# A change to a kernel

A Trainium2 kernel in raw Bass. Each change is traced through the code before it is run; then its result is given, and at the end why.

## The inputs

From the reference program:

~~~python
D_MODEL = 1024
BATCH = 1
SEQ = 512
DEPTH = 1
GRID_W = 64
CTX_LEN = 256
N_Q_HEADS = 8
N_KV_HEADS = 2
HEAD_DIM = 64
GROUP = N_Q_HEADS // N_KV_HEADS
ATTN_DIM = N_Q_HEADS * HEAD_DIM
KV_DIM = N_KV_HEADS * HEAD_DIM
CONV_DIM = D_MODEL - ATTN_DIM
MIX_DIM = ATTN_DIM + CONV_DIM
CONV_K = 3
OFF_K = ATTN_DIM
OFF_V = OFF_K + KV_DIM
OFF_B = OFF_V + KV_DIM
OFF_C = OFF_B + CONV_DIM
OFF_U = OFF_C + CONV_DIM
MIX_IN_DIM = OFF_U + CONV_DIM
D_FF = 2816
N_MOD = 9
ROPE_THETA = 10000.0
Q_BLOCK = 128
ATTN_SCALE = HEAD_DIM ** -0.5
EPS = 1e-6
CHUNK = 64
N_META = 16
DN_HEADS = 8
DN_DK = 128
DN_DV = 256
DN_CONV = 4
DN_QK = DN_HEADS * DN_DK
DN_V = DN_HEADS * DN_DV
SB_HEADS = 8
SB_DH = 128
SB_W = SB_HEADS * SB_DH
SB_BLOCK = 128
D_FF_2 = -(-8 * D_MODEL // (3 * 256)) * 256
PROJ_WIDTH = 2 * DN_QK + 2 * DN_V + 2 * DN_HEADS + 3 * SB_W + 2 * D_MODEL
RMS_EPS = 1e-6
L2_EPS = 1e-6
_drawn_inputs = setup_inputs
def setup_inputs(seed=0):
    out = dict(first_inputs(seed))
    for name, value in second_inputs(seed + 1).items():
        if name != "x":
            out[name + "_2"] = value
    return out
def setup_inputs(seed=0):
    import zlib
    import numpy as np
    out = dict(_drawn_inputs(seed))
    spreads = {}
    factors = {'norm_ffn1': 5.793,
     'q_norm': 8.0,
     'k_norm': 8.0,
     'attn_out_norm': 4.316,
     'conv_out_norm': 4.358,
     'norm_ffn2': 6.478,
     'norm_mix_gain_2': 4.062,
     'dn_out_norm_gain_2': 8.0,
     'sb_q_norm_gain_2': 27.492,
     'sb_k_norm_gain_2': 26.957,
     'norm_ffn_gain_2': 12.953}
    for name, (base, spread) in spreads.items():
        noise = np.random.default_rng([zlib.crc32(name.encode()), seed]).standard_normal(out[name].shape)
        drawn = base * np.exp(spread * noise) if base else spread * noise
        out[name] = __import__('jax').numpy.asarray(drawn.astype(out[name].dtype))
    for name, factor in factors.items():
        out[name] = (out[name] * factor).astype(out[name].dtype)
    return out
~~~

## The kernel

This version passes the check below. Parts that the changes do not touch are left out, as marked.

~~~python
from contextlib import ExitStack
import concourse.bass as bass
from concourse import mybir
BASE = 16512
TOP = 229344
P = 128
F32 = mybir.dt.float32
F32R = mybir.dt.float32r
ALU = mybir.AluOpType
ACT = mybir.ActivationFunctionType
AX = mybir.AxisListType
D = 1024
KT = 8
TX = 512
TC = 256
T1 = TX + TC
T2 = 528
NH = 8
FF = 22
# ... lines 20 to 44 left out
SIZES = [P] * 4 + [16]
# ... lines 46 to 71 left out
def delta_order():
    first = products("w_proj", [1 + j for j in range(4)] + [7 + j for j in range(4)] + [5, 6])
# ... lines 74 to 160 left out
DELTA = delta_order()
# ... lines 162 to 170 stand in the diff
    def ada(j):
        plan.extend(("w_ada", 8 * j + i, 8, False) for i in range(8))
# ... lines 173 to 205 left out
    for n, (name, i, nt, parts) in enumerate(plan):
# ... lines 207 to 217 left out
PLAN = unit_plan()
RAW, PARTS = 3, 4
UNIT = {u[:2]: n for n, u in enumerate(PLAN)}
SPLITS = [n for n, u in enumerate(PLAN) if u[3]]
SPLIT = {n: m for m, n in enumerate(SPLITS)}
ADA = {n: a for a, n in enumerate(n for n, u in enumerate(PLAN) if not u[3] and u[1] // 8 not in (2, 3, 4))}
# ... lines 224 to 229 stand in the diff
           (split_of("w_proj", 1), split_of("w_o2", 0))]
LOW = ["pool" if any(a <= m < b for a, b in _POOLED) else "dve" for m in range(len(SPLITS))]
# ... lines 232 to 234 left out
        self.order, self.last, self.held, self.of = list(banks), {}, {}, {}
    def use(self, name, sem, value, keep=False):
        bank = self.order.pop(0)
        self.of[name] = (bank, self.last.get(bank))
        self.last[bank] = (sem, value)
        if keep:
            self.held[name] = bank
        else:
            self.order.append(bank)
# ... lines 244 to 247 left out
class Line:
# ... lines 249 to 252 left out
        self.before = None
        self.table = None
    def wait_ge(self, sem, value):
        if value > self.met.get(sem.name, 0):
            self.met[sem.name] = value
            self.e.wait_ge(sem, value)
    def own(self):
        if self.before is not None:
            self.wait_ge(*self.before)
    def then_inc(self, instruction, sem):
        instruction.then_inc(sem, 1)
        self.sent[sem.name] = self.sent.get(sem.name, 0) + 1
        self.before = (sem, self.sent[sem.name])
# ... lines 266 to 273 left out
    def copy(self, out, in_, sem):
        self.act(out, in_, ACT.Copy, sem)
    def tt(self, out, a, b, op, sem):
        self.own()
        self.then_inc(self.e.tensor_tensor(out, a, b, op), sem)
    def ts(self, out, a, s1, s2, op0, op1, sem):
        self.own()
        if s2 is None:
            self.then_inc(self.e.tensor_scalar(out, a, s1, None, op0), sem)
        else:
            self.then_inc(self.e.tensor_scalar(out, a, s1, s2, op0, op1), sem)
    def stt(self, out, a, s, b, op0, op1, sem):
        self.own()
        self.then_inc(self.e.scalar_tensor_tensor(out=out, in0=a, scalar=s, in1=b, op0=op0, op1=op1), sem)
# ... lines 288 to 290 left out
class Signals:
# ... lines 292 to 310 stand in the diff
        self.q_raw, self.q_sq, self.q_mm, self.q_ln, self.q_v, self.q_exp = (
            new("q_raw"), new("q_sq"), new("q_mm"), new("q_ln"), new("q_v"), new("q_exp"))
# ... lines 313 to 317 left out
        self.conv_in, self.conv_u, self.conv = new("conv_in"), new("conv_u"), new("conv")
        self.dg_dve, self.dg_act, self.gate_turn, self.gate_col = (
# ... lines 320 to 327 stand in the diff
            new("p_pair"), new("p_u"), new("p_turn"), new("p_ut"), new("p_level"))
        self.p_x, self.p_xc, self.p_um, self.p_us = new("p_x"), new("p_xc"), new("p_um"), new("p_us")
        self.p_vt, self.p_vs, self.p_qg, self.p_kg = new("p_vt"), new("p_vs"), new("p_qg"), new("p_kg")
        self.s_k, self.s_r, self.s_v, self.s_vc, self.s_d, self.s_o, self.s_s, self.s_oc = (
            new("s_k"), new("s_r"), new("s_v"), new("s_vc"), new("s_d"), new("s_o"), new("s_s"), new("s_oc"))
        self.n_sq, self.n_mm, self.n_ln, self.n_v, self.n_exp, self.n_step, self.n_z, self.n_hi, self.n_lo = (
# ... lines 334 to 342 stand in the diff
        self.pv, self.oc, self.oc_hi, self.oc_lo, self.sb_branch = (
            new("pv"), new("oc"), new("oc_hi"), new("oc_lo"), new("sb_branch"))
        self.sig, self.gated = new("sig"), new("gated")
        self.mix_add, self.final, self.o2_add = new("mix_add"), new("final"), new("o2_add")
class Mem:
    def __init__(self, nc, at):
        self.nc, self.at = nc, at
    def put(self, name, shape, dt=F32):
        n = 4
        for d in shape[1:]:
            n *= d
        t = self.nc.alloc_sbuf_tensor_at(name, shape, dt, offset=self.at)
        self.at += (n + 31) // 32 * 32
        assert self.at <= TOP, (name, self.at - TOP)
        return t
class Tiles:
    def __init__(self, nc):
        mem = Mem(nc, BASE)
        self.small = mem.put("small", [P, NSMALL])
        self.const = mem.put("const", [P, NCONST])
        self.raw = [mem.put(f"w_raw{i}", [P, 8, P]) for i in range(RAW)]
        self.hi = [mem.put(f"w_hi{i}", [P, 8, P], F32R) for i in range(PARTS)]
        self.lo = [mem.put(f"w_lo{i}", [P, 8, P], F32R) for i in range(PARTS)]
        self.M = mem.put("M", [P, 9, KT, 2])
        self.AM = mem.put("AM", [P, 3, KT, 2])
        self.GM = mem.put("GM", [P, 2, KT, 2])
        self.sc = mem.put("sc", [P, 16])
        self.pick = mem.put("pick", [P, 4])
        low = mem.at
        high = low + 2 * 4 * TX * 4 + 512
        mem = Mem(nc, high)
        self.xh = mem.put("x1h", [P, KT, T1], F32R)
        self.xl = mem.put("x1l", [P, KT, T1], F32R)
        after_xn = mem.at
        self.X = mem.put("X", [P, KT, T1])
# ... lines 378 to 383 stand in the diff
        self.row = mem.put("row", [2, 2, 512])
        t = Mem(nc, low)
# ... lines 386 to 388 left out
        self.const1 = mem.put("const1", [P, NCONST1])
# ... lines 390 to 432 left out
        self.S = mem.put("S", [P, 2 * P])
# ... lines 434 to 441 left out
        mem.at = self.fs_at
# ... lines 443 to 456 left out
    def c1(self, name):
        a, n = CONST1[name]
        return self.const1[:, a:a + n]
ADD_AT, ADD_PER = [0, 48, 72], [2, 1, 1]
SQUARES = {0: 0, 1: 1, 4: 2, 5: 3, 7: 4}
DIRECT = {2: 0, 3: 4, 6: 8}
MOD_AT, MOD_PER = {0: 0, 1: 16, 2: 32, 3: 40, 4: 48, 6: 56}, {0: 2, 1: 2, 2: 1, 3: 1, 4: 1, 6: 1}
DMM = {2: 0, 3: 3, 6: 6}
US = [0, 3, 6, 9, 11, 13, 14]
XC = [0, 2, 4, 6, 7, 8, 9]
# ... lines 467 to 473 stand in the diff
RAW_AT = {u: n + 1 for n, u in enumerate(ev[2] for ev in DELTA + STICK
# ... lines 475 to 479 left out
class Banks:
    def __init__(self, s):
# ... lines 482 to 489 stand in the diff
        r.use(("ada", 5, 1), s.ada_row, 12)
        r.use(("adaturn", 5), s.ada_m, 6)
# ... lines 492 to 556 left out
    def ada(self, r, s, j):
        r.use(("ada", j, 0), s.ada_row, 2 * j + 1)
        r.use(("ada", j, 1), s.ada_row, 2 * j + 2)
        r.use(("adaturn", j), s.ada_m, j + 1)
# ... lines 561 to 674 left out
def tensor(e, s, t, B, ps):
    w = Line(e)
    cs = t.cs
    def bank_of(name):
        bank, before = B.of[name]
        if before is not None:
            w.wait_ge(*before)
# ... lines 682 to 684 left out
    def quantum(name, i, k, xh, xl, cols, ready=None, first=0):
        m = split_of(name, i)
        nt = PLAN[SPLITS[m]][2]
        hi, lo = t.hi[m % PARTS], t.lo[m % PARTS]
        if k == 0:
            w.wait_ge(s.high, m + 1)
            low_of(m)
        out = pair(ps, bank_of(("p", m)))
        kk = (k + first) % nt
        if ready is not None:
            w.wait_ge(ready[0], ready[2] + kk + 1)
            w.wait_ge(ready[1], ready[2] + kk + 1)
        for j, (c0, n) in enumerate(cols):
            for p, (a, x) in enumerate(((hi, xh), (hi, xl), (lo, xh))):
                ins = e.matmul(out[:, 512 * j:512 * j + n], a[:, kk, :], x[:, kk, c0:c0 + n],
                               start=k == 0 and p == 0, stop=k == nt - 1 and p == 2)
        if k == nt - 1:
            w.then_inc(ins, s.product)
    def product(name, i, xh, xl, cols, ready=None, first=0):
        for k in range(PLAN[UNIT[name, i]][2]):
            quantum(name, i, k, xh, xl, cols, ready, first)
    def ada_units(j, u):
        bank = pair(ps, bank_of(("ada", j, u)))
# ... lines 708 to 715 stand in the diff
            w.then_inc(ins, s.ada)
    def ada_sum(j, u):
# ... lines 718 to 721 left out
            ins = e.matmul(bank[0:2, 0:512], t.pick[:, 2 * v:2 * v + 2], t.ada_acc[:, u, v, :], start=v == 0, stop=v == 1)
# ... lines 723 to 728 stand in the diff
                              cs("ident", 2, 2))
        w.then_inc(ins, s.ada_turn)
    def ada(j):
        ada_units(j, 0)
        ada_units(j, 1)
        ada_turn(j)
    def total(occ, acc, cols):
        out = pair(ps, bank_of(("sum", occ)))
        w.wait_ge(s.const, 16)
        w.wait_ge(s.square_sum, 7 * SQUARES[occ] + 7)
        for j, (c0, n) in enumerate(cols):
            ins = e.matmul(out[:, 512 * j:512 * j + n], cs("ones"), acc[:, c0:c0 + n], start=True, stop=True)
        w.then_inc(ins, s.sum_mm)
    def total_direct(occ, sq, tiles, cols):
# ... lines 743 to 749 left out
    def ffn(n, xh, xl, hh, hl, cols, occ):
# ... lines 751 to 759 stand in the diff
                    ada_turn(ADA_TURNS[f])
                if n == 1 and f == 0:
                    ada_turn(8)
# ... lines 763 to 770 stand in the diff
    ada_units(5, 1)
    ada_turn(5)
    ada_units(6, 0)
    ada_units(6, 1)
    for ev in QKV:
# ... lines 776 to 781 left out
        elif ev[0] == "ones":
            i = ev[1]
            out = pair(ps, bank_of(ev))
            w.wait_ge(s.const1, 16)
# ... lines 786 to 804 left out
    for ev in ATTENTION:
# ... lines 806 to 834 left out
        elif ev[0] == "mm":
            m = split_of("w_mix_in", ev[2])
            if ev[3] == 0:
                w.wait_ge(s.high, m + 1)
# ... lines 839 to 841 left out
            hi, lo = t.hi[m % PARTS], t.lo[m % PARTS]
            for p, (a, x) in enumerate(((hi, t.xh), (hi, t.xl), (lo, t.xh))):
                ins = e.matmul(out, a[:, k, :], x[:, k, 0:TX], start=k == 0 and p == 0, stop=k == KT - 1 and p == 2)
            if k == KT - 1:
                w.then_inc(ins, s.product)
# ... lines 847 to 853 left out
    for k in range(KT):
        m = split_of("w_mix_out", k)
        if k == 0:
            w.wait_ge(s.high, m + 1)
            low_of(m)
            for kk in (4, 5, 6, 7, 0, 1, 2, 3):
                at = 16 + (kk - 4 if kk >= 4 else kk + 4) + 1
                w.wait_ge(s.mod_hi, at)
                w.wait_ge(s.mod_lo, at)
                out = pair(ps, bank_of(("p", m)))
                hi, lo = t.hi[m % PARTS], t.lo[m % PARTS]
# ... lines 865 to 888 left out
        for i, (r, (c0, n)) in enumerate(((0, COLS2[0]), (0, COLS2[1]), (32, COLS2[0]), (32, COLS2[1]))):
# ... lines 890 to 896 left out
        for c0, n, C in WIDE:
# ... lines 898 to 904 left out
    def turn(h):
        UT = t.UT[h % 2]
        for i, (c0, n, C) in enumerate(WIDE):
# ... lines 908 to 914 left out
        for i, (c0, n, C) in enumerate(WIDE[:XC[lv] - XC[lv - 1]]):
# ... lines 916 to 928 left out
        c0, n, C = WIDE[0 if i in (0, 1, 3) else 1]
# ... lines 930 to 937 left out
        for i, (c0, n, C) in enumerate(WIDE[:XC[lv] - XC[lv - 1]]):
# ... lines 939 to 991 left out
        for i, (c0, n) in enumerate(COLS2):
# ... lines 993 to 996 left out
    def l2(h, i, ev):
        w.wait_ge(s.l2_sq, 2 * h + i + 1)
        for j, (c0, n) in enumerate(COLS2):
            bank = ps[:, bank_of((*ev, j)), :]
            w.then_inc(e.matmul(bank[:, 0:n], cs("ones"), t.r[0][:, c0:c0 + n], start=True, stop=True), s.l2_mm)
    def branch(h, k):
# ... lines 1003 to 1009 left out
        hi, lo = t.hi[m % PARTS], t.lo[m % PARTS]
        for j, (c0, n) in enumerate(COLS2):
# ... lines 1012 to 1050 left out
    def head_norm(h, i, ev):
        w.wait_ge(s.k_sq, 2 * h + i + 1)
        for j, (c0, n) in enumerate(COLS2):
            bank = ps[:, bank_of((*ev, j)), :]
            w.then_inc(e.matmul(bank[:, 0:n], cs("ones"), t.sr[2][:, c0:c0 + n], start=True, stop=True), s.k_mm)
    def scores(h, jb):
        n = SIZES[jb]
        w.wait_ge(s.k_norm, 3 * h + 3)
        for i, (c0, wd) in enumerate(SPANS[jb]):
# ... lines 1060 to 1062 left out
    def stick_values(h):
        w.wait_ge(s.k_raw, RAW_AT[49 + 3 * h + 2])
        for i, (c0, n, C) in enumerate(WIDE):
# ... lines 1066 to 1074 left out
        for i, (c0, wd) in enumerate(SPANS[jb]):
# ... lines 1076 to 1086 left out
        for i, (c0, wd) in enumerate(COLS2):
# ... lines 1088 to 1094 left out
    def stick_branch(h, k):
        m = split_of("w_bsb", h)
        if k == 0:
            w.wait_ge(s.high, m + 1)
# ... lines 1099 to 1102 left out
        hi, lo = t.hi[m % PARTS], t.lo[m % PARTS]
        for j, (c0, n) in enumerate(COLS2):
            for p, (a, b) in enumerate(((hi, t.sbh), (hi, t.sbl), (lo, t.sbh))):
                ins = e.matmul(out[:, 512 * j:512 * j + n], a[:, k, :], b[:, 0, c0:c0 + n], start=p == 0, stop=p == 2)
        w.then_inc(ins, s.product)
# ... lines 1108 to 1131 left out
def scalar(e, s, t, B, ps, ins, x_spill, h_spill):
# ... lines 1133 to 1135 left out
    def highs(m, last):
        while split[0] <= min(m + PARTS, last):
            n = split[0]
# ... lines 1139 to 1148 stand in the diff
        else:
            w.wait_ge(s.ada, ADA[UNIT["w_ada", 8 * j + 4 * u + 3]] + 1)
        w.wait_ge(s.ada_turn, j)
        w.copy(t.row[:, u, :], pair(ps, B.of["ada", j, u][0])[0:2, 0:512], s.ada_row)
    def ada_rows(j):
        ada_row(j, 0)
        ada_row(j, 1)
    def square(occ, k, src, acc, sq):
        if k >= 3:
            w.wait_ge(s.square_sum, 7 * SQUARES[occ] + k - 2)
        w.act(acc if k == 0 else sq[k % 2], src, ACT.Square, s.square)
    def square_direct(occ, k, src, sq):
        if k >= 2:
            w.wait_ge(s.dmm, DMM[occ] + k - 1)
# ... lines 1163 to 1171 left out
        w.act(y, tt, ACT.Exp, s.root_exp, scale=-0.5)
    def mod_hi(occ, k, hi, z):
        w.wait_ge(s.mod_ab, MOD_AT[occ] + MOD_PER[occ] * (k + 1))
        w.copy(hi[:, k, :], z[k % 4], s.mod_hi)
    def ffn(n, hh, sl, hf, cols, src, occ, acc, sq, last):
        for p, (f0, nf) in enumerate(FF_PARTS):
            def hidden(f):
                w.wait_ge(s.ff_mul, FF * n + f + 1)
                w.copy(hh[:, f - f0, :], hf[f % 2], s.ff_hi)
            for f in range(f0, f0 + nf):
# ... lines 1182 to 1187 left out
                w.wait_ge(s.product, DONE[m])
                w.wait_ge(s.ff_mul, max(FF * n + f - 1, 0))
                w.act(as_halves(sl[f % 2], cols), halves(pair(ps, B.of["p", m][0]), cols), ACT.Silu, s.ff_silu)
                highs(m, last)
            for k in range(KT):
# ... lines 1193 to 1196 left out
                if p == 2 and occ is not None and k > 0:
                    w.wait_ge(s.ff_add, added(n, p, k - 1))
                    square(occ, k - 1, src[:, k - 1, :], acc, sq)
        if occ is not None:
# ... lines 1201 to 1222 stand in the diff
    e.dma_start(x_spill, t.X[:, :, 0:TX]).then_inc(s.x_out, 16)
    ada_row(5, 0)
# ... lines 1225 to 1232 left out
    w.wait_ge(s.product, end_of("w_out1_2", KT - 1))
    w.wait_ge(s.x_out, 16)
    w.wait_ge(s.mod_ab, 32)
    e.dma_start(t.const1[:], ins["const1"]).then_inc(s.const1, 16)
    last = split_of("w_mix_in", 18)
    for ev in QKV + [("mm", None, 7, 0)]:
        if ev[0] == "mm" and ev[3] == 0:
            i = ev[2]
            if 0 < i < 7:
# ... lines 1242 to 1245 left out
                w.wait_ge(s.product, DONE[m])
# ... lines 1247 to 1252 left out
        elif ev[0] == "ones":
            i = ev[1]
            T = TX if i < 4 else T1
# ... lines 1256 to 1259 left out
        elif ev[0] == "vturn":
            m = split_of("w_mix_in", 6)
            w.wait_ge(s.product, DONE[m])
# ... lines 1263 to 1279 left out
    def conv_in(j):
        i, which = divmod(j, 3)
        m = split_of("w_mix_in", 7 + j)
        w.wait_ge(s.product, DONE[m])
# ... lines 1284 to 1303 left out
    w.wait_ge(s.product, end_of("w_mix_in", 18))
# ... lines 1305 to 1313 left out
    for occ, src in ((2, t.mixc), (3, t.att)):
# ... lines 1315 to 1321 left out
    last = split_of("w_mix_out", KT - 1)
# ... lines 1323 to 1339 left out
    last = split_of("w_out2_2", KT - 1)
# ... lines 1341 to 1351 left out
    last = split_of("w_proj", 88)
# ... lines 1353 to 1388 left out
        for c0, n, C in WIDE:
            w.act(t.DT[0:n, c0:c0 + C, 0:n], t.DT[0:n, c0:c0 + C, 0:n], ACT.Exp, s.p_exp)
        for c0, n, C in WIDE:
            w.act(t.ekd[0:n, c0:c0 + C], t.ekd[0:n, c0:c0 + C], ACT.Exp, s.p_exp)
        w.act(t.gB[:], t.gB[:], ACT.Exp, s.p_exp)
    def turn(h):
        for i, (c0, n, C) in enumerate(WIDE):
# ... lines 1396 to 1398 left out
        for i, (c0, n, C) in enumerate(WIDE[:XC[lv] - XC[lv - 1]]):
# ... lines 1400 to 1420 left out
        for i, (c0, n) in enumerate(COLS2):
# ... lines 1422 to 1441 left out
    def l2(h, i, ev):
        w.wait_ge(s.l2, 2 * h + i)
        for j, (c0, n) in enumerate(COLS2):
# ... lines 1445 to 1463 left out
        if ended is not None and ev[0] in ("mm", "branch", "silu"):
# ... lines 1465 to 1506 left out
    w.wait_ge(s.product, PRODUCT["w_bdn", 2 * NH - 1, 3])
    w.wait_ge(s.n_lo, 2 * NH)
    w.wait_ge(s.branch, KT * NH)
    def square_head(h, i):
        w.wait_ge(s.k_mm, 4 * h + 2 * i)
        w.act(t.sr[2][:], t.Fs[h % 2][:, i, :], ACT.Square, s.k_sq)
    def head_norm(h, i, ev):
        w.wait_ge(s.k_norm, 3 * h + 2 * i)
        for j, (c0, n) in enumerate(COLS2):
            w.wait_ge(s.k_mm, 4 * h + 2 * i + j + 1)
# ... lines 1517 to 1521 left out
        for i, (c0, wd) in enumerate(SPANS[jb]):
# ... lines 1523 to 1531 left out
        for i, (c0, n, C) in enumerate(WIDE):
# ... lines 1533 to 1539 left out
    def weighed(h):
        for i, (c0, n) in enumerate(COLS2):
# ... lines 1542 to 1544 left out
        if h > 0:
            w.wait_ge(s.product, PRODUCT["w_bsb", h - 1, KT - 1])
# ... lines 1547 to 1549 left out
        if ended is not None and ev[0] in ("mm", "branch", "qsq", "ksq"):
# ... lines 1551 to 1580 left out
    last = len(SPLITS) - 1
    w.wait_ge(s.product, end_of("w_proj", 88))
# ... lines 1583 to 1593 left out
def vector(e, s, t, B, ps):
    w = Line(e)
    sm, cs = t.sm, t.cs
    split = [0, 0]
# ... lines 1598 to 1607 stand in the diff
                acc = t.ada_acc[:, u, c, :]
                if k == 0:
# ... lines 1610 to 1612 left out
    def lows(m, last):
        while split[0] <= min(m + PARTS, last):
            n = split[0]
            split[0] += 1
            for at in range(split[1], SPLITS[n]):
                if at in ADA_V:
                    ada_weigh(*divmod(PLAN[at][1], 8))
            split[1] = SPLITS[n]
# ... lines 1621 to 1627 stand in the diff
        ap = pair(ps, B.of["adaturn", j][0])
        w.wait_ge(s.ada_turn, j + 1)
# ... lines 1630 to 1636 stand in the diff
    def root(occ, v, tt, y):
        w.wait_ge(s.root_exp, occ + 1)
# ... lines 1639 to 1641 left out
    def mod_lo(occ, k, lo, hi, z):
        w.wait_ge(s.mod_hi, KT * occ + k + 1)
        w.tt(lo[:, k, :], z, hi[:, k, :].bitcast(F32), ALU.subtract, s.mod_lo)
    def modulate(occ, x, y, groups, i, j, hi, lo, z, beside=None):
        for k in range(KT):
            zk = z[k % 4]
            if k >= 4:
                w.wait_ge(s.mod_hi, KT * occ + k - 3)
# ... lines 1650 to 1656 stand in the diff
            if k:
                mod_lo(occ, k - 1, lo, hi, z[(k - 1) % 4])
            if beside is not None and k == 6:
                beside()
        mod_lo(occ, KT - 1, lo, hi, z[(KT - 1) % 4])
    def gained(occ, x, y, gain, hi, lo, z):
        for k in range(KT):
            if k >= 4:
                w.wait_ge(s.mod_hi, KT * occ + k - 3)
# ... lines 1666 to 1669 left out
    def ffn(n, x, hh, hl, sl, hf, cols, groups, gate, last):
        def gated_product(f, m):
            w.wait_ge(s.product, DONE[m])
            w.wait_ge(s.ff_silu, FF * n + f + 1)
            if f >= 2:
                w.wait_ge(s.ff_hi, FF * n + f - 1)
            w.tt(as_halves(hf[f % 2], cols), as_halves(sl[f % 2], cols), halves(pair(ps, B.of["p", m][0]), cols),
                 ALU.mult, s.ff_mul)
        def hidden(f, f0):
            w.wait_ge(s.ff_hi, FF * n + f + 1)
            w.tt(hl[:, f - f0, :], hf[f % 2], hh[:, f - f0, :].bitcast(F32), ALU.subtract, s.ff_lo)
        def add(k, m):
            w.wait_ge(s.product, DONE[m])
# ... lines 1683 to 1690 left out
        for p, (f0, nf) in enumerate(FF_PARTS):
            for f in range(f0, f0 + nf):
# ... lines 1693 to 1700 left out
                if n == 0:
                    if f - 1 in ADA_TURNS:
# ... lines 1703 to 1712 stand in the diff
                    gated_product(f0 + nf - 1, m - 1)
# ... lines 1714 to 1720 left out
        add(KT - 1, split_of(f"w_out{n + 1}_2", KT - 1))
# ... lines 1722 to 1734 stand in the diff
    root_v(1, D, f[2], COLS1)
# ... lines 1736 to 1739 left out
    w.wait_ge(s.product, end_of("w_out1_2", KT - 1))
    w.wait_ge(s.mod_hi, 2 * KT)
    ada(6)
    w.wait_ge(s.const1, 16)
    for ev in QKV:
        if ev[0] == "ones":
            i = ev[1]
            T = TX if i < 4 else T1
            raw, v, tt, y = (a[:, 0:T] for a in t.qk[i % 2][0:4])
# ... lines 1749 to 1755 left out
        elif ev[0] == "rot":
            i = ev[1]
            raw, v, tt, y = (a[:] for a in t.qk[i % 2][0:4])
# ... lines 1759 to 1774 left out
    def largest(n):
# ... lines 1776 to 1778 left out
        w.then_inc(e.reduce_max(x[:, 0:1], pair(ps, B.of["score", n][0])[:, 0:T1], AX.X), s.softmax)
# ... lines 1780 to 1786 left out
    def convolved(i):
        m = split_of("w_mix_in", 9 + 3 * i)
        w.wait_ge(s.product, DONE[m])
# ... lines 1790 to 1811 left out
    w.wait_ge(s.product, end_of("w_mix_in", 18))
# ... lines 1813 to 1819 left out
    last = split_of("w_mix_out", KT - 1)
    w.wait_ge(s.sum_mm, 4)
    for i in range(KT):
# ... lines 1823 to 1827 left out
        if i >= 3:
            w.wait_ge(s.mod_hi, KT * 2 + i - 2)
# ... lines 1830 to 1853 left out
    last = split_of("w_out2_2", KT - 1)
# ... lines 1855 to 1863 left out
    last = split_of("w_proj", 88)
# ... lines 1865 to 1891 left out
        for c0, n, C in WIDE:
# ... lines 1893 to 1909 left out
        for c0, n, C in WIDE:
# ... lines 1911 to 1917 left out
        for c0, n, C in WIDE:
# ... lines 1919 to 1923 left out
        for i, (c0, n, C) in enumerate(WIDE):
# ... lines 1925 to 1936 left out
        c0, n, C = WIDE[0 if i in (0, 1, 3) else 1]
# ... lines 1938 to 1948 left out
        for i, (c0, n, C) in enumerate(WIDE[:XC[lv] - XC[lv - 1]]):
# ... lines 1950 to 1977 left out
        for i, (c0, n) in enumerate(COLS2):
# ... lines 1979 to 1990 left out
    def l2(h, i, ev):
        y = t.r[5][:]
        for j, (c0, n) in enumerate(COLS2):
# ... lines 1994 to 2002 stand in the diff
        u = split_of("w_bdn", 2 * h + k // 4)
        w.wait_ge(s.product, PRODUCT["w_bdn", 2 * h + k // 4, k % 4])
# ... lines 2005 to 2011 left out
    w.wait_ge(s.mod_hi, 5 * KT)
# ... lines 2013 to 2057 left out
    def head_norm(h, i, ev):
        v, tt, y = t.sr[5][:], t.sr[0][:], t.sr[1][:]
        for j, (c0, n) in enumerate(COLS2):
# ... lines 2061 to 2069 stand in the diff
            w.ts(dst, dst, float(P) ** -0.5, None, ALU.mult, None, s.k_norm)
    def softplus(h, jb):
        n, lo = SIZES[jb], jb * P
# ... lines 2073 to 2077 left out
    def less(h, jb):
        n, lo = SIZES[jb], jb * P
        for i, (c0, wd) in enumerate(SPANS[jb]):
# ... lines 2081 to 2085 left out
    def strict(h, jb):
        n, lo = SIZES[jb], jb * P
# ... lines 2088 to 2090 left out
    def stick_branch(h, k):
        w.wait_ge(s.product, PRODUCT["w_bsb", h, k])
# ... lines 2093 to 2132 left out
    w.wait_ge(s.product, end_of("w_proj", 88))
    last = len(SPLITS) - 1
# ... lines 2135 to 2137 left out
    for k in range(KT):
        m = split_of("w_o2", k)
        lows(m - 1, last)
        w.wait_ge(s.product, DONE[m])
# ... lines 2142 to 2147 left out
def gpsimd(e, s, t, B):
# ... lines 2149 to 2151 left out
    def lows(m, last):
        while split[0] <= min(m + PARTS, last):
            n = split[0]
# ... lines 2155 to 2161 stand in the diff
            w.wait_ge(s.square, KT * SQUARES[occ] + k + 1)
            w.tt(acc, acc, sq[k % 2], ALU.add, s.square_sum)
    def modulate(occ, root, x, y, z):
        w.wait_ge(s.root, 3 * (root + 1))
        for k in (2, 5):
            if k >= 4:
                w.wait_ge(s.mod_hi, KT * occ + k - 3)
                w.wait_ge(s.mod_lo, KT * occ + k - 3)
            w.tt(z[k % 4], x[:, k, :], y, ALU.mult, s.mod_pool)
    w.memset(t.pick[:], 0.0, s.pick)
# ... lines 2172 to 2179 stand in the diff
    w.wait_ge(s.x_out, 16)
    w.wait_ge(s.mod_lo, 2 * KT)
    w.wait_ge(s.mod_hi, 2 * KT)
    w.memset(t.cu[:], 0.0, s.zeros)
    w.memset(t.vp[:], 0.0, s.zeros)
    last = split_of("w_mix_in", 18)
    w.wait_ge(s.const1, 16)
# ... lines 2187 to 2201 left out
    w.wait_ge(s.mod_lo, 5 * KT)
    w.wait_ge(s.mod_hi, 5 * KT)
    w.memset(t.craw[:], 0.0, s.zeros)
    w.memset(t.gbt[:], 0.0, s.zeros)
    last = split_of("w_proj", 88)
    lows(split_of("w_proj", 0), last)
    def decay(h):
        for i, (c0, n, C) in enumerate(WIDE):
# ... lines 2210 to 2213 left out
        for i, (c0, n, C) in enumerate(WIDE[:XC[lv] - XC[lv - 1]]):
# ... lines 2215 to 2223 left out
        if ended is not None and ev[0] in ("mm", "branch", "silu"):
# ... lines 2225 to 2254 left out
        if ended is not None and ev[0] in ("mm", "branch"):
# ... lines 2256 to 2261 left out
    sums(7, t.f2[5][:], [t.f2[2][:], t.f2[3][:]])
# ... lines 2263 to 2269 stand in the diff
                w.wait_ge(s.low_pool if LOW[m] == "pool" else s.low_dve, LOW_COUNT[m])
            elif before in ADA:
# ... lines 2272 to 2278 stand in the diff
def program(nc, ins, out):
# ... lines 2280 to 2298 left out
    def put(name, a, at=0):
        c[:, CONST[name][0] + at:CONST[name][0] + at + a.shape[1]] = a
# ... lines 2301 to 2338 left out
    def put(name, v, rows=P):
        s, n = SMALL[name]
        sm[0:rows, s:s + n] = v
# ... lines 2342 to 2395 left out
    ins = {n: nc.dram_tensor("in_" + n, v.shape, F32, kind="ExternalInput").ap() for n, v in a.items()}
# ... lines 2397 to 2401 left out
~~~

## The check

Each version is built for the chip and then run in the instruction-level simulator with its race detector on. The run must end, and the outputs must be finite and agree with the reference within bounds. A version can fail by a data race, a semaphore race, a deadlock, NaN or inf, wrong values, a read of memory that it has not written, or a refusal by the build. The simulator fills memory that was never written with NaN and refuses most reads of bytes that still belong to an earlier tile. The race detector takes semaphore waits and drains, with what follows from them, as order. Queue order serves between TensorE's matmuls and transposes, except in the row-tile case below; on another engine it does not order a compute instruction's write after an earlier compute instruction's read, whatever the distance. It also counts as data races, when nothing orders them, two engines on one PSUM bank and 32-partition quadrant, reads included; two matmuls from different row tiles of one tiling mode into one bank and quadrant; and two Pool instructions in which different Q7 cores both read or both write the same 16 partitions, the cores being counted from each operand's start partition. A wait on an engine's compute instruction covers its earlier compute instructions. Most reads of SBUF or PSUM bytes last written under another tensor's name are refused, padding included.

## Change 1, to the kernel above

~~~diff
--- before.py
+++ after.py
@@ -162,9 +162,9 @@
 STICK = stick_order()
 QKV = qkv_order()
 ATTENTION = attention_order()
-ADA_UNITS = {f: [(2, 2 * f), (2, 2 * f + 1)] for f in range(4)}
+ADA_UNITS = {1: [(2, 0), (2, 1), (2, 2)], 2: [(2, 3), (2, 4), (2, 5)], 3: [(2, 6), (2, 7)]}
 ADA_UNITS.update({f: [(3 + (f - 4) // 8, (f - 4) % 8)] for f in range(4, 20)})
-ADA_SUMS = {2: (2, 0), 4: (2, 1), 8: (3, 0), 12: (3, 1), 16: (4, 0), 20: (4, 1)}
+ADA_SUMS = {3: (2, 0), 4: (2, 1), 8: (3, 0), 12: (3, 1), 16: (4, 0), 20: (4, 1)}
 ADA_TURNS = {5: 2, 13: 3, 21: 4}
 def unit_plan():
     plan = []
@@ -224,6 +224,10 @@
 ADA_V = {n: a for a, n in enumerate(n for n, u in enumerate(PLAN) if not u[3] and u[1] // 8 in (2, 3, 4))}
 PRODUCT = {u: n + 1 for n, u in enumerate(finish_order(PLAN))}
 DONE = [PRODUCT[(*PLAN[n][:2], {"w_bdn": 3, "w_bsb": 7}.get(PLAN[n][0], 0))] for n in SPLITS]
+EARLY = {n: divmod(n - RAW, 3) for n in range(RAW, RAW + 12)}
+def ring(n):
+    r = n if n < RAW else n - len(EARLY)
+    return r % RAW, r // RAW + 1
 def split_of(name, i):
     return SPLIT[UNIT[name, i]]
 _POOLED = [(split_of("w_mix_in", 0), split_of("w_mix_out", 0)),
@@ -292,19 +296,21 @@
     def __init__(self, nc, ctx):
         def new(name):
             return ctx.enter_context(nc.semaphore(name))
-        self.small, self.const, self.x, self.const1 = new("small"), new("const"), new("x"), new("const1")
+        self.small, self.const, self.const1 = new("small"), new("const"), new("const1")
+        self.x = [new("x_first"), new("x_second")]
         self.x_out, self.x_back, self.meta = new("x_out"), new("x_back"), new("meta")
         self.h_out, self.h_back, self.out = new("h_out"), new("h_back"), new("out")
         self.raw = [new(f"raw{i}") for i in range(RAW)]
+        self.early = [new(f"early{i}") for i in range(len(EARLY) // 3)]
         self.high, self.low_dve, self.low_pool = new("high"), new("low_dve"), new("low_pool")
         self.product, self.ada = new("product"), new("ada")
         self.ada_v, self.ada_sum, self.pick = new("ada_v"), new("ada_sum"), new("pick")
         self.silu_c, self.ada_row, self.ada_turn, self.ada_m = new("silu_c"), new("ada_row"), new("ada_turn"), new("ada_m")
-        self.gains = new("gains")
+        self.step = new("step")
         self.square, self.square_sum, self.sum_mm = new("square"), new("square_sum"), new("sum_mm")
         self.dsq, self.dmm = new("dsq"), new("dmm")
         self.root_ln, self.root_v, self.root_exp, self.root = new("root_ln"), new("root_v"), new("root_exp"), new("root")
-        self.mod_dve, self.mod_pool, self.mod_ab = new("mod_dve"), new("mod_pool"), new("mod_ab")
+        self.mod_pool, self.mod_ab = new("mod_pool"), new("mod_ab")
         self.mod_hi, self.mod_lo = new("mod_hi"), new("mod_lo")
         self.ff_silu, self.ff_mul, self.ff_hi, self.ff_lo, self.ff_add = (
             new("ff_silu"), new("ff_mul"), new("ff_hi"), new("ff_lo"), new("ff_add"))
@@ -320,8 +326,8 @@
             new("dg_dve"), new("dg_act"), new("gate_turn"), new("gate_col"))
         self.d_raw, self.d_tap, self.d_silu, self.z_raw, self.z_silu = (
             new("d_raw"), new("d_tap"), new("d_silu"), new("z_raw"), new("z_silu"))
-        self.l2_sq, self.l2_mm, self.l2_ln, self.l2_v, self.l2_exp, self.l2_step, self.l2 = (
-            new("l2_sq"), new("l2_mm"), new("l2_ln"), new("l2_v"), new("l2_exp"), new("l2_step"), new("l2"))
+        self.l2_sq, self.l2_mm, self.l2_ln, self.l2_v, self.l2_exp, self.l2 = (
+            new("l2_sq"), new("l2_mm"), new("l2_ln"), new("l2_v"), new("l2_exp"), new("l2"))
         self.p_bc, self.p_gb, self.p_dt, self.p_exp, self.p_incl, self.p_gl, self.p_lt = (
             new("p_bc"), new("p_gb"), new("p_dt"), new("p_exp"), new("p_incl"), new("p_gl"), new("p_lt"))
         self.p_pair, self.p_u, self.p_turn, self.p_ut, self.p_level = (
@@ -334,9 +340,8 @@
             new("n_sq"), new("n_mm"), new("n_ln"), new("n_v"), new("n_exp"), new("n_step"), new("n_z"),
             new("n_hi"), new("n_lo"))
         self.branch = new("branch")
-        self.k_raw, self.k_sq, self.k_mm, self.k_ln, self.k_v, self.k_exp, self.k_step, self.k_norm = (
-            new("k_raw"), new("k_sq"), new("k_mm"), new("k_ln"), new("k_v"), new("k_exp"), new("k_step"),
-            new("k_norm"))
+        self.k_raw, self.k_sq, self.k_mm, self.k_ln, self.k_v, self.k_exp, self.k_norm = (
+            new("k_raw"), new("k_sq"), new("k_mm"), new("k_ln"), new("k_v"), new("k_exp"), new("k_norm"))
         self.z_mm, self.z_copy, self.z_abs, self.z_ln, self.z_sp, self.vt_mm, self.vt = (
             new("z_mm"), new("z_copy"), new("z_abs"), new("z_ln"), new("z_sp"), new("vt_mm"), new("vt"))
         self.w_mm, self.w_sub, self.w_exp, self.w_out = new("w_mm"), new("w_sub"), new("w_exp"), new("w_out")
@@ -378,6 +383,8 @@
         self.h1h = mem.put("h1h", [P, 8, T1], F32R)
         self.h1l = mem.put("h1l", [P, 8, T1], F32R)
         t = Mem(nc, low)
+        self.early = Mem(nc, after_xn + 4 * KT * T1).put("w_early", [P, len(EARLY), 2, 512])
+        self.z1 = Mem(nc, after_xn - 4 * KT * T1).put("z1", [P, KT, T1])
         self.f1 = [(t if i < 5 else mem).put(f"f1_t{i}", [P, T1]) for i in range(6)]
         self.ada_acc = mem.put("ada_acc", [P, 2, 2, 512])
         mem.at = max(mem.at, TOP - 4224)
@@ -467,7 +474,7 @@
 SPANS = [[(0, 264), (264, 264)]] + [[(jb * P, T2 - jb * P)] for jb in range(1, 5)]
 SPAN_AT = [0, 2, 3, 4, 5, 6]
 W_AT = {4: 0, 3: 1, 2: 2, 1: 3, 0: 4}
-POOLED = {0: 0, 1: 2, 3: 4}
+POOLED = {1: 0, 3: 2}
 SUB_AT = {4: 0, 3: 2, 2: 4, 1: 6, 0: 8}
 def added(n, p, k):
     return ADD_AT[n] + ADD_PER[n] * (KT * p + k + 1)
@@ -482,8 +489,10 @@
         self.of = {}
         r = Ring([0, 1, 2, 3])
         self.ada(r, s, 0)
+        r.use(("ada", 1, 0), s.ada_row, 3)
         r.use(("sum", 0), s.root_v, 1)
-        self.ada(r, s, 1)
+        r.use(("ada", 1, 1), s.ada_row, 4)
+        r.use(("adaturn", 1), s.ada_m, 2)
         self.ffn(r, s, 0)
         r.use(("ada", 5, 0), s.ada_row, 11)
         r.use(("sum", 1), s.root_v, 2)
@@ -708,8 +717,13 @@
         w.wait_ge(s.silu_c, 1)
         for v in range(4):
             n = UNIT["w_ada", 8 * j + 4 * u + v]
-            w.wait_ge(s.raw[n % RAW], 16 * (n // RAW + 1))
-            a = t.raw[n % RAW][:].rearrange("p a b -> p (a b)").rearrange("p (a b) -> p a b", a=2)
+            if n in EARLY:
+                w.wait_ge(s.early[EARLY[n][0]], 16)
+                a = t.early[:, n - RAW, :, :]
+            else:
+                slot, turn = ring(n)
+                w.wait_ge(s.raw[slot], 16 * turn)
+                a = t.raw[slot][:].rearrange("p a b -> p (a b)").rearrange("p (a b) -> p a b", a=2)
             for i in range(2):
                 k = 2 * v + i
                 ins = e.matmul(bank[0:2, 0:512], t.sc[:, 2 * k:2 * k + 2], a[:, i, :], start=k == 0, stop=k == KT - 1)
@@ -723,6 +737,7 @@
         w.then_inc(ins, s.ada_sum)
     def ada_turn(j):
         bank = pair(ps, bank_of(("adaturn", j)))
+        w.wait_ge(s.const, 16)
         w.wait_ge(s.ada_row, 2 * j + 2)
         for i in range(8):
             ins = e.transpose(bank[:, 2 * i:2 * i + 2], t.row[:, i // 4, (i % 4) * P:(i % 4 + 1) * P],
@@ -751,9 +766,13 @@
         name = f"w_in{n + 1}"
         for p, (f0, nf) in enumerate(FF_PARTS):
             for f in range(f0, f0 + nf):
-                ready = (s.mod_hi, s.mod_lo, KT * occ) if f == 0 else None
-                product(name, f, xh, xl, cols, ready)
-                product(name, FF + f, xh, xl, cols)
+                if f == 0:
+                    for k in range(KT):
+                        quantum(name, f, k, xh, xl, cols, (s.mod_hi, s.mod_lo, KT * occ))
+                        quantum(name, FF + f, k, xh, xl, cols)
+                else:
+                    product(name, f, xh, xl, cols)
+                    product(name, FF + f, xh, xl, cols)
                 if n == 0 and f in ADA_SUMS:
                     ada_sum(*ADA_SUMS[f])
                 if n == 0 and f in ADA_TURNS:
@@ -763,8 +782,10 @@
             for k in range(KT):
                 product(f"w_out{n + 1}_{p}", k, hh, hl, cols, (s.ff_hi, s.ff_lo, FF * n + f0) if k == 0 else None)
     ada(0)
+    ada_units(1, 0)
     total(0, t.f1[5], COLS1)
-    ada(1)
+    ada_units(1, 1)
+    ada_turn(1)
     ffn(0, t.xh, t.xl, t.h1h, t.h1l, COLS1, 0)
     ada_units(5, 0)
     total(1, t.f1[5], COLS1)
@@ -1139,10 +1160,11 @@
             split[0] += 1
             at = SPLITS[n]
             nt = PLAN[at][2]
-            w.wait_ge(s.raw[at % RAW], 16 * (at // RAW + 1))
+            slot, filled = ring(at)
+            w.wait_ge(s.raw[slot], 16 * filled)
             if n >= PARTS:
                 w.wait_ge(s.product, DONE[n - PARTS])
-            w.copy(t.hi[n % PARTS][:, 0:nt, :], t.raw[at % RAW][:, 0:nt, :], s.high)
+            w.copy(t.hi[n % PARTS][:, 0:nt, :], t.raw[slot][:, 0:nt, :], s.high)
     def ada_row(j, u):
         if j in (2, 3, 4):
             w.wait_ge(s.ada_sum, 2 * (j - 2) + u + 1)
@@ -1201,22 +1223,26 @@
             w.wait_ge(s.ff_add, added(n, 2, KT - 1))
             square(occ, KT - 1, src[:, KT - 1, :], acc, sq)
     e.dma_start(t.small[:], ins["small"]).then_inc(s.small, 16)
+    for i in range(2):
+        e.dma_start(t.X[:, 4 * i:4 * i + 4, :].rearrange("p a b -> p (a b)"),
+                    ins["x"][:, 4 * T1 * i:4 * T1 * (i + 1)]).then_inc(s.x[i], 16)
     e.dma_start(t.const[:], ins["const"]).then_inc(s.const, 16)
-    e.dma_start(t.X[:].rearrange("p a b -> p (a b)"), ins["x"]).then_inc(s.x, 16)
     w.wait_ge(s.small, 16)
     w.act(t.sc[:], sm("c", 0, 16), ACT.Silu, s.silu_c)
-    w.wait_ge(s.x, 16)
     for k in range(KT):
+        w.wait_ge(s.x[k // 4], 16)
         square(0, k, t.X[:, k, :], t.f1[5][:], [t.f1[0][:], t.f1[1][:]])
     ada_rows(0)
     w.wait_ge(s.const, 16)
     root_ln(0, D, t.f1[3][:], COLS1)
     root_exp(t.f1[4][:], t.f1[3][:])
-    ada_rows(1)
+    ada_row(1, 0)
+    last = split_of("w_out1_2", KT - 1)
+    highs(split_of("w_in1", FF) - PARTS, last)
+    ada_row(1, 1)
     z1 = [a[:] for a in t.f1[0:4]]
     for k in range(KT):
         mod_hi(0, k, t.xh, z1)
-    last = split_of("w_out1_2", KT - 1)
     highs(split_of("w_in1", 0) - 1, last)
     ffn(0, t.h1h, [a[:] for a in t.f1[0:2]], [a[:] for a in t.f1[2:4]], COLS1, t.X, 1, t.f1[5][:],
         [t.f1[0][:], t.f1[1][:]], last)
@@ -1598,10 +1624,11 @@
     def ada_weigh(j, v):
         n = UNIT["w_ada", 8 * j + v]
         u = v // 4
-        w.wait_ge(s.raw[n % RAW], 16 * (n // RAW + 1))
+        slot, filled = ring(n)
+        w.wait_ge(s.raw[slot], 16 * filled)
         w.wait_ge(s.ada_sum, max(2 * (j - 3) + u + 1, 0))
         w.wait_ge(s.silu_c, 1)
-        a = t.raw[n % RAW][:].rearrange("p a b -> p (a b)").rearrange("p (a b) -> p a b", a=2)
+        a = t.raw[slot][:].rearrange("p a b -> p (a b)").rearrange("p (a b) -> p a b", a=2)
         for i in range(2):
             k = 2 * (v % 4) + i
             for c in range(2):
@@ -1621,7 +1648,7 @@
             if LOW[n] == "dve":
                 nt = PLAN[SPLITS[n]][2]
                 w.wait_ge(s.high, n + 1)
-                w.tt(t.lo[n % PARTS][:, 0:nt, :], t.raw[SPLITS[n] % RAW][:, 0:nt, :],
+                w.tt(t.lo[n % PARTS][:, 0:nt, :], t.raw[ring(SPLITS[n])[0]][:, 0:nt, :],
                      t.hi[n % PARTS][:, 0:nt, :].bitcast(F32), ALU.subtract, s.low_dve)
     def ada(j):
         bias = sm("b_ada", 8 * j, 8).unsqueeze(2).broadcast_to([P, 8, 2])
@@ -1630,7 +1657,7 @@
         w.tt(t.M[:, j, :, :], ap[:, 0:16].rearrange("p (a b) -> p a b", b=2), bias, ALU.add, s.ada_m)
     def scales(i, j, gain):
         g = sm(gain, 0, 8).unsqueeze(2).broadcast_to([P, KT, 2])
-        w.stt(t.AM[:, i, :, :], t.M[:, j, :, :], 1.0, g, ALU.add, ALU.mult, s.gains)
+        w.stt(t.AM[:, i, :, :], t.M[:, j, :, :], 1.0, g, ALU.add, ALU.mult, s.step)
     def root_v(occ, dim, v, cols):
         w.wait_ge(s.root_ln, occ + 1)
         w.ts(as_halves(v, cols), halves(pair(ps, B.of["sum", occ][0]), cols), 1.0 / dim, EPS, ALU.mult, ALU.add, s.root_v)
@@ -1650,7 +1677,7 @@
             if k % 3 == 2:
                 w.wait_ge(s.mod_pool, POOLED[occ] + k // 3 + 1)
             else:
-                w.tt(zk, x[:, k, :], y, ALU.mult, s.mod_dve)
+                w.tt(zk, x[:, k, :], y, ALU.mult, s.step)
             for g, (c0, n) in enumerate(groups):
                 w.ts(zk[:, c0:c0 + n], zk[:, c0:c0 + n], t.AM[:, i, k, g:g + 1], t.M[:, j, k, g:g + 1], ALU.mult,
                      ALU.add, s.mod_ab)
@@ -1703,10 +1730,10 @@
                         ada(ADA_TURNS[f - 1])
                 elif n == 1 and f == 1:
                     ada(8)
-                    w.ts(t.GM[:, 1, :, :], t.M[:, 8, :, :], 0.5, None, ALU.mult, None, s.gains)
+                    w.ts(t.GM[:, 1, :, :], t.M[:, 8, :, :], 0.5, None, ALU.mult, None, s.step)
                 lows(m, last)
             if n == 0 and p == 0:
-                w.ts(t.GM[:, 0, :, :], t.M[:, 2, :, :], 0.5, None, ALU.mult, None, s.gains)
+                w.ts(t.GM[:, 0, :, :], t.M[:, 2, :, :], 0.5, None, ALU.mult, None, s.step)
             for k in range(KT):
                 m = split_of(f"w_out{n + 1}_{p}", k)
                 if k == 0:
@@ -1722,13 +1749,26 @@
     G1 = [(0, TX), (TX, TC)]
     f = [a[:] for a in t.f1]
     w.wait_ge(s.small, 16)
+    for k in range(1, KT):
+        w.wait_ge(s.square, k + 1)
+        w.tt(f[5], f[5], f[k % 2], ALU.add, s.square_sum)
     ada(0)
     root_v(0, D, f[2], COLS1)
     root(0, f[2], f[3], f[4])
+    for k in range(KT):
+        w.tt(t.z1[:, k, :], t.X[:, k, :], f[4], ALU.mult, s.step)
+    last = split_of("w_out1_2", KT - 1)
+    lows(split_of("w_in1", FF) - PARTS, last)
     ada(1)
     scales(0, 1, "norm_ffn1")
-    modulate(0, t.X, f[4], G1, 0, 0, t.xh, t.xl, f[0:4])
-    last = split_of("w_out1_2", KT - 1)
+    for k in range(KT):
+        w.wait_ge(s.mod_hi, max(k - 3, 0))
+        for g, (c0, n) in enumerate(G1):
+            w.ts(f[k % 4][:, c0:c0 + n], t.z1[:, k, c0:c0 + n], t.AM[:, 0, k, g:g + 1], t.M[:, 0, k, g:g + 1], ALU.mult,
+                 ALU.add, s.mod_ab)
+        if k:
+            mod_lo(0, k - 1, t.xl, t.xh, f[(k - 1) % 4])
+    mod_lo(0, KT - 1, t.xl, t.xh, f[(KT - 1) % 4])
     lows(split_of("w_in1", 0) - 1, last)
     ffn(0, t.X, t.h1h, t.h1l, f[0:2], f[2:4], COLS1, G1, t.GM[:, 0], last)
     scales(1, 4, "norm_mix")
@@ -1994,9 +2034,9 @@
             w.wait_ge(s.l2_ln, 4 * h + 2 * i + j + 1)
             w.ts(t.r[1][:, c0:c0 + n], ps[:, B.of[(*ev, j)][0], 0:n], 1.0, EPS, ALU.mult, ALU.add, s.l2_v)
         w.wait_ge(s.l2_exp, 2 * h + i + 1)
-        w.stt(t.r[2][:], y, -0.5, t.r[1][:], ALU.mult, ALU.mult, s.l2_step)
-        w.tt(t.r[2][:], t.r[2][:], y, ALU.mult, s.l2_step)
-        w.stt(y, t.r[2][:], 1.5, y, ALU.add, ALU.mult, s.l2_step)
+        w.stt(t.r[2][:], y, -0.5, t.r[1][:], ALU.mult, ALU.mult, s.step)
+        w.tt(t.r[2][:], t.r[2][:], y, ALU.mult, s.step)
+        w.stt(y, t.r[2][:], 1.5, y, ALU.add, ALU.mult, s.step)
         dst = t.QK[h % 3][:, i, :]
         w.stt(dst, dst, float(P) ** -0.5 if i == 0 else 1.0, y, ALU.mult, ALU.mult, s.l2)
     def branch(h, k):
@@ -2061,9 +2101,9 @@
             w.wait_ge(s.k_ln, 4 * h + 2 * i + j + 1)
             w.ts(v[:, c0:c0 + n], ps[:, B.of[(*ev, j)][0], 0:n], 1.0 / P, EPS, ALU.mult, ALU.add, s.k_v)
         w.wait_ge(s.k_exp, 2 * h + i + 1)
-        w.stt(tt, y, -0.5, v, ALU.mult, ALU.mult, s.k_step)
-        w.tt(tt, tt, y, ALU.mult, s.k_step)
-        w.stt(y, tt, 1.5, y, ALU.add, ALU.mult, s.k_step)
+        w.stt(tt, y, -0.5, v, ALU.mult, ALU.mult, s.step)
+        w.tt(tt, tt, y, ALU.mult, s.step)
+        w.stt(y, tt, 1.5, y, ALU.add, ALU.mult, s.step)
         dst = t.Fs[h % 2][:, i, :]
         w.stt(dst, dst, sm("sbq" if i == 0 else "sbk"), y, ALU.mult, ALU.mult, s.k_norm)
         if i == 0:
@@ -2155,7 +2195,7 @@
             split[0] += 1
             if LOW[n] == "pool":
                 w.wait_ge(s.high, n + 1)
-                w.tt(t.lo[n % PARTS][:], t.raw[SPLITS[n] % RAW][:], t.hi[n % PARTS][:].bitcast(F32), ALU.subtract,
+                w.tt(t.lo[n % PARTS][:], t.raw[ring(SPLITS[n])[0]][:], t.hi[n % PARTS][:].bitcast(F32), ALU.subtract,
                      s.low_pool)
     def sums(occ, acc, sq):
         for k in range(1, KT):
@@ -2172,8 +2212,6 @@
     w.memset(t.pick[:, 0:1], 1.0, s.pick)
     w.memset(t.pick[:, 3:4], 1.0, s.pick)
     f = [a[:] for a in t.f1]
-    sums(0, f[5], f[0:2])
-    modulate(0, 0, t.X, f[4], f[0:4])
     sums(1, f[5], f[0:2])
     modulate(1, 1, t.X, f[4], f[0:4])
     w.wait_ge(s.product, end_of("w_out1_2", KT - 1))
@@ -2263,7 +2301,13 @@
 def sync(e, s, t, ins, out):
     w = Line(e)
     for n, (name, i, nt, parts) in enumerate(PLAN):
-        before = n - RAW
+        if n in EARLY:
+            g, first = EARLY[n]
+            if first == 0:
+                e.dma_start(t.early[:, 3 * g:3 * g + 3, :, :].rearrange("p a b c -> p a (b c)"),
+                            ins[name][i:i + 3].rearrange("a p b -> p a b")).then_inc(s.early[g], 16)
+            continue
+        before = n - RAW if n >= 2 * RAW + len(EARLY) else n - RAW - len(EARLY)
         if before >= 0:
             if PLAN[before][3]:
                 m = SPLIT[before]
@@ -2272,7 +2316,8 @@
                 w.wait_ge(s.ada, ADA[before] + 1)
             else:
                 w.wait_ge(s.ada_v, 4 * (ADA_V[before] + 1))
-        e.dma_start(t.raw[n % RAW][:, 0:nt, :].rearrange("p a b -> p (a b)"), ins[name][i]).then_inc(s.raw[n % RAW], 16)
+        slot = ring(n)[0]
+        e.dma_start(t.raw[slot][:, 0:nt, :].rearrange("p a b -> p (a b)"), ins[name][i]).then_inc(s.raw[slot], 16)
     w.wait_ge(s.ff_add, added(2, 2, KT - 1))
     e.dma_start(out, t.H[:, :, 16:T2]).then_inc(s.out, 16)
     w.wait_ge(s.out, 16)
~~~

### Trace

1. The hunks, in order.
   - `ADA_UNITS`, `ADA_SUMS`: placement of the j=2 ada units.
   - `EARLY`, `ring`: units 3 to 14 leave the raw ring.
   - Signals: `x` becomes two semaphores, four `early` are added, and `step` replaces `gains`, `mod_dve`, `l2_step`, `k_step`.
   - Tiles: `w_early` and `z1` are placed over other tensors.
   - `POOLED` loses occurrence 0.
   - Banks: `sum 0` moves between the two ada-1 banks.
   - Tensor: early operands, a const wait in `ada_turn`, interleaved quanta at f=0, split ada 1.
   - Scalar: ring slots, x in two DMAs, first `highs` earlier.
   - Vector: sums of occurrence 0, `z1`, own modulation loop.
   - Pool: `sums(0)` and `modulate(0)` removed.
   - Sync: grouped early DMAs and new ring waits.

2. Ring arithmetic. `ring(0..2)` gives slots 0, 1, 2 with turn 1. `ring(15)`: r=3, slot 0, turn 2. `ring(16)`: slot 1, turn 2. `ring(17)`: slot 2, turn 2. `ring(18)`: r=6, slot 0, turn 3. In sync, n=15 gives `before` = 15-3-12 = 0, n=17 gives 2, and n=18 reaches `2 * RAW + len(EARLY)` = 18, so `before` = 15. Each refill waits for the last user of its own slot. No stale turn remains.

3. Early units. n=3 gives (0,0), n=6 (1,0), n=9 (2,0), n=12 (3,0), so four DMAs of three units. TensorE waits `s.early[g] >= 16`, with one DMA per semaphore, the full count that the Trainium skill's DMA page requires. Unit 15 stays in the ring. The SBUF destination keeps partitions first.

4. Space and aliasing. `w_early` is 12*2*512*4 = 49152 bytes, placed after X. `h1h` and `h1l` are 8*768*4 = 24576 bytes each, so they cover exactly those bytes. The first `h1h` write waits `ff_mul`, which follows `product` of the first FFN units. TensorE completes in order, so its ada reads are finished. `z1` starts at `after_xn - 24576`, exactly `x1l`. Vector reads `z1[:, k]` in trip k and `mod_lo` writes `xl[:, k-1]` afterwards, so slice k-1 was already read. For k=7 the final `mod_lo(0, 7)` comes after its read. Each of these vector instructions begins with `own()`, which orders the chain.

5. Banks. Ring order: ada 0 takes 0, 1, 2; `("ada",1,0)` 3; `("sum",0)` 0; `("ada",1,1)` 1; `adaturn 1` 2. TensorE takes the same order. `ada_row` counts 3 and 4 match scalar's order: `ada_row(1, 0)` and then `ada_row(1, 1)`.

6. Does the early `highs`/`lows` call deadlock? With `split_of("w_in1", FF)` as split 1, the argument is -3 and `m + PARTS` is 1, so splits 0 and 1 are made. They need raw units 16 and 17, whose refills need ada counts 2 and 3. Those come from TensorE's ada 0 units, which need only small and weights. The highs have n below 4 and no product wait. Vector then reaches `ada(1)`, whose turn needs `ada_row(1, 1)` after the highs. Nothing circular appears.

7. Quanta at f=0. Quantum(f, k) and quantum(FF+f, k) alternate in separate bank pairs; f finishes at k=7 before FF+f does, so the `product` order is unchanged. `mod_hi` and `mod_lo` waits precede each k.

8. Modulation 0. Vector makes two `mod_ab` increments per k, as `MOD_PER[0]` = 2. At k=4 it waits `mod_hi >= 1`, the copy of f[0]; at k=7, 4. `POOLED` {1: 0, 3: 2} fits two pool increments per remaining call.

9. `step` has only vector incrementing it in the printed lines, so `sent` and the hardware count agree there. Left-out users of the old names are not visible.

10. `square_sum` now has two producers. Vector does k=1..7 of occurrence 0: `w.tt(f[5], f[5], f[k % 2], ALU.add, s.square_sum)`, bringing it to 7. Pool then starts at `sums(1, f[5], f[0:2])`. How does each engine wait for itself? `then_inc` does `self.sent[sem.name] = self.sent.get(sem.name, 0) + 1` and stores `self.before = (sem, self.sent[sem.name])`. `own()` waits that value. Each engine builds its own `Line(e)`; the initialising lines are left out, yet `self.sent` stands beside the per-engine `self.met`.

11. Vector, first trips: its sent count goes 1, 2, ..., 7 with the semaphore at 0, so its waits are exact. Scalar's `square(0, k)` waits `square_sum >= k - 2`, which also holds.

12. Pool, occurrence 1. At k=1 `own()` waits the last `pick` memset, and the add raises the semaphore from 7 to 8, but pool's `sent` becomes 1. At k=2 `own()` waits `square_sum >= 1`, true since vector's first increment. At k=7 it waits 6, also already true. Before the change the seven adds of `sums(0, ...)` put pool's sent at 7, so k=2 waited for 8.

13. Does another wait close it? Add k waits `s.square >= 8 + k + 1`. Scalar's square k (k >= 3) waited `square_sum >= 7 + k - 2`, which proves adds up to k-2, never k-1. At k=2 the square has no such wait. So add 2 reads `f1_t5` with add 1's write of it unproved; at k=5 only add 3 is covered, not add 4; at k=7 add 5, not add 6. The accesses are a read-after-write and write-after-write on the same SBUF bytes. Between compute instructions the check gives queue order only to TensorE's matmuls and transposes, except in the row-tile case, and the skill's GPSIMD page says that completion does not hold back the next Pool instruction.

14. Could it be a semaphore race instead? Pool's first increment follows `square >= 10`, which scalar issues after the occurrence-0 root, itself after `total` waited 7. Increments of the two producers are ordered, so absolute waits such as `7 * SQUARES[occ] + 7` remain sound. Only pool's self-waits have lost seven counts. Values would probably come out right in time, as squares arrive slowly.

15. Weighing. The ring, aliases, banks and modulation close. The remaining fault is the Pool accumulation into `f1_t5` from the first add pair of occurrence 1, present on every schedule for a detector that follows waits. It would escape only if the unseen lines shared `sent` among engines. The forecast is a data race.

Verdict before the run: it fails with a data race (chance of passing: 14 in 100).

### Result

The version failed with a data race.

~~~text
RaceCondition: Single-core race (core 0)
READ(f1_t5_79) without proper synchronization with prior op WRITE(f1_t5_79) which is Pool instruction #9, but this READ is only synchronized with Pool instructions through #7.
Prior Instruction I-11467 :  PL TensorTensor wait:S[pick]>=3 out=[dt.float32@f1_t5_79_set:[[768, 128], [1, 768]]] in=[dt.float32@f1_t5_79_set:[[768, 128], [1, 768]], dt.float32@f1_t1_75_set:[[768, 128], [1, 768]]] op=AluOpType.add  update:S[square_sum]++1
Current Instruction I-11470 :  PL TensorTensor wait:S[square_sum]>=1 out=[dt.float32@f1_t5_79_set:[[768, 128], [1, 768]]] in=[dt.float32@f1_t5_79_set:[[768, 128], [1, 768]], dt.float32@f1_t0_74_set:[[768, 128], [1, 768]]] op=AluOpType.add  update:S[square_sum]++1
~~~

## Trying a fix

Steps 10 to 13 found it: I-11467 is Pool's k=1 add on `f1_t5`, Pool instruction #9, and I-11470 its k=2 add, waiting `square_sum>=1` and synchronized only through #7. Pool's `sent` must start at Vector's seven, making that wait 8; seeding it mends every later self-wait.

~~~diff
--- before.py
+++ after.py
@@ -2213,4 +2213,5 @@
     w.memset(t.pick[:, 3:4], 1.0, s.pick)
     f = [a[:] for a in t.f1]
+    w.sent[s.square_sum.name] = 7 * SQUARES[1]
     sums(1, f[5], f[0:2])
     modulate(1, 1, t.X, f[4], f[0:4])
~~~

Pool's adds of occurrence 1 now record 8 to 14, so add 2 waits for 8 and each add waits for the one before it. Vector's seven increments precede `total(0)` and thus Pool's first, so the absolute counts stay sound and no wait exceeds the reachable count. Later Pool sums continue the same count. The risk is a fault in the new modulation, early weights or left-out lines that this race hid. Chance of passing: 86 in 100.

The patched version passed the check.

The run confirms that seeding Pool's count at seven closes the race, and it showed no second fault; the patched version was not run on a chip. This cures the fault: the second add of occurrence 1 again waits for the first, as before the change, and the change loses nothing. That later Pool sums continue the count rests partly on left-out lines. A wait inside `sums` for `7 * SQUARES[occ] + k - 1` would be another place to mend, untried.

## Why change 1 failed

The deciding rule is the check's: between compute instructions queue order serves only TensorE's matmuls and transposes, except in the row-tile case, so an add on Pool needs an explicit drain after the add before it, or a wait, its own or one that follows from others, that cannot pass before that add has completed. Before the change Pool made the adds of occurrences 0 and 1 alike, so through them its own count and the semaphore's value were equal, and the same call of `own()` gave the order.

On a chip the harm is unclear. The Trainium skill's GPSIMD page warns about partitions that a different core wrote; both adds cover the same 128 partitions, so each core likely rereads its own share. Not run.

The trace in hindsight. Steps 12 and 13 decided it, and both hold: the self-wait that is already met, and no other wait covering the add before. Step 10 rested on left-out lines for a separate `sent` per engine; the wait for 1 printed in the message settles that. Step 13 also leans on the GPSIMD page, whose stale-read warning concerns different cores, so it supports the finding less than the check's own rule does. Step 14's view that the absolute waits stay sound fits the pass: the patched version leaves them, the shared semaphore and both producers as they were and corrects only Pool's count. It also keeps the ring, aliases and bank order of steps 2 to 5.

To carry over. When work moves to another engine but keeps its semaphore, recount every self-wait that uses a per-engine count: increments from the other producer let it pass early, even where absolute waits still add up.
